# A change to a kernel

A Trainium2 kernel in raw Bass. Each change is traced through the code before it is run; then its result is given, and at the end why.

## The inputs

From the reference program:

~~~python
D_MODEL = 1024
BATCH = 1
SEQ = 256
DEPTH = 2
CTX_LEN = 256
GRID_W = 64
HEAD_DIM = 64
ROPE_BASE = 10000.0
EPS = 1e-6
CHUNK = 128
D_RET = D_MODEL // 2
D_MLSTM = D_MODEL // 2
H_RET = D_RET // HEAD_DIM
H_MLSTM = D_MLSTM // HEAD_DIM
CONV_W = 3
AB_IN = 4 * D_RET + 4 * D_MLSTM + 4 * H_MLSTM
AB_SPLITS = tuple(int(s) for s in np.cumsum([D_RET] * 4 + [D_MLSTM] * 4))
H_ATTN = D_MODEL // HEAD_DIM
H_KV = 4
GQA_G = H_ATTN // H_KV
WINDOW = 128
BLK = 128
ATTN_IN = D_MODEL + 2 * H_KV * HEAD_DIM
D_FF = ((8 * D_MODEL // 3 + 255) // 256) * 256
N_MIXERS = 2
N_LAYERS_A = (DEPTH + 1) // 2
N_LAYERS_B = DEPTH // 2
N_MOD = 6
MLA_HEADS = 16
Q_LORA = 512
KV_LORA = 256
QK_NOPE = 64
QK_ROPE = 32
V_HEAD = 64
ROPE_THETA = 10000.0
Q_BLOCK = 128
MASK_VALUE = -1e30
GDN_HEADS = 8
GDN_DK = 128
GDN_DV = 128
CONV_K = 4
CHUNK_2 = 64
D_FF_2 = 2816
N_EXPERTS = 8
TOP_K = 2
D_FF_EXPERT = 1408
MLA_IN = Q_LORA + KV_LORA + QK_ROPE
_drawn_inputs = setup_inputs
def setup_inputs(seed=0):
    out = dict(first_inputs(seed))
    for name, value in second_inputs(seed + 1).items():
        if name != "x":
            out[name + "_2"] = value
    return out
def setup_inputs(seed=0):
    import zlib
    import numpy as np
    out = dict(_drawn_inputs(seed))
    spreads = {}
    factors = {'norm_w': 3.653,
     'ret_norm_w': 6.27,
     'mlstm_conv_b': 8.0,
     'mlstm_norm_w': 8.0,
     'attn_q_norm_w': 8.0,
     'attn_k_norm_w': 8.0,
     'attn_sink': 8.0,
     'norm_mix_2': 2.932,
     'mla_q_norm_2': 7.936,
     'mla_kv_norm_2': 3.218,
     'gdn_out_norm_2': 10.787,
     'norm_ffn_2': 8.0}
    for name, (base, spread) in spreads.items():
        noise = np.random.default_rng([zlib.crc32(name.encode()), seed]).standard_normal(out[name].shape)
        drawn = base * np.exp(spread * noise) if base else spread * noise
        out[name] = __import__('jax').numpy.asarray(drawn.astype(out[name].dtype))
    for name, factor in factors.items():
        out[name] = (out[name] * factor).astype(out[name].dtype)
    return out
~~~

## The kernel

This version passes the check below. Parts that the changes do not touch are left out, as marked.

~~~python
import math
from contextlib import ExitStack, contextmanager
import concourse.bass as bass
from concourse import mybir
F32 = mybir.dt.float32
I32 = mybir.dt.int32
ALU = mybir.AluOpType
ACT = mybir.ActivationFunctionType
X = mybir.AxisListType.X
P = 128
D = 1024
KD = D // P
L = 256
T2 = 512
EPS = 1e-6
HD = 64
# ... lines 17 to 56 left out
class Count:
    def __init__(self):
        self.n, self.i, self.per = 0, None, 0
    def next(self):
        self.n += 1
        return self.n if self.i is None else self.i * self.per + self.n
    def ahead(self, k):
        return self.n - k if self.i is None else self.i * self.per + (self.n - k)
    def place(self, places):
        assert self.i is None or self.per % places == 0
        return (self.n - 1) % places
# ... lines 68 to 70 left out
        before = {}
# ... lines 72 to 78 left out
def build(nc, A, out, stop=99):
    ctx = ExitStack()
    with ctx:
# ... lines 82 to 101 left out
        xT = at(room(KD * T2), KD, T2)
        h0 = room(KD * T2)
        hT = at(h0, KD, T2)
# ... lines 105 to 114 left out
        rstd = at(room(T2), T2)
# ... lines 116 to 124 left out
        def const(name, rows=(0, P)):
            a, w = CONST[name]
            return at(const0 + a, w, rows=rows)
        ident = const("ident")
# ... lines 129 to 140 left out
        banks = ctx.enter_context(nc.psum_tensor("banks", [P, 8, 512], F32))
        PS = [banks[:, i, :] for i in range(8)]
# ... lines 143 to 150 left out
        def col(name, first=0, n=None):
            g, r, m = col_at[name]
            n = m - first if n is None else n
            return pack_cols[:, g, r + first:r + first + n]
        s = {}
        for name in (
            "const_loaded", "vectors_loaded", "x_loaded", "phase_loaded", "rows_loaded", "packs_turned", "packs_copied",
            "cond_ready", "x_turned", "x_copied", "panel_used", "ada_ready", "ada_taken", "gain_ready",
            "square_ready", "sum_ready", "mean_ready", "rstd_ready", "scaled", "h_ready",
# ... lines 160 to 162 left out
            "gates_split", "moved_ready", "moved_taken", "picks_ready", "most_ready", "acc_ready", "acc_step", "rows_ready", "out_stored",
            "strip_exped", "strip_made", "mix_rows_made", "mix_rows_stored", "floor_cleared", "floor_moved", "mix_cols_ready",
# ... lines 165 to 171 stand in the diff
            "g_scaled", "g_final_turned", "g_final",
            "tok_turned", "tok_copied", "sum_cleared",
# ... lines 174 to 185 left out
        xin = work(0, 4, D)
# ... lines 187 to 334 left out
        def _(sp):
            panels = Count()
            def load(k, n, halves):
                m = panels.next()
                place = panels.place(NSLOT)
                if panels.i is not None or panels.n > NSLOT:
                    sp.wait_ge(s["panel_used"], panels.ahead(NSLOT))
                dst = slot(place, k, n)
                for ks, ns, src in halves:
                    sp.dma_start(dst[:, ks, ns], src).then_inc(panel_loaded[place], 16)
# ... lines 345 to 370 left out
            for j, name in enumerate(("x", "ctx")):
                sp.dma_start(work(2 * j * D, 2, D), A[name].rearrange("a (t p) n -> p (a t) n", p=P)).then_inc(s["x_loaded"], 16)
# ... lines 373 to 375 left out
            if stop >= 1:
# ... lines 377 to 381 left out
                def spread_ctx(h):
                    sp.dma_start(mix_ctx[h], mix_rows[h:h + 1, 0:768].to_broadcast([P, 768])).then_inc(mix_loaded[h], 16)
                def spread_lat(h):
                    sp.dma_start(mix_lat[h][:, 0:768], mix_rows[h:h + 1, 768:1536].to_broadcast([P, 768])).then_inc(mix_loaded[8 + h], 16)
                    for d in range(2):
                        sp.dma_start(mix_lat[h][:, 768 + d * T2:768 + d * T2 + L],
                                     mix_rows[h:h + 1, 1536 + d * L:1792 + d * L].to_broadcast([P, L])).then_inc(mix_loaded[8 + h], 16)
# ... lines 389 to 423 left out
            if stop >= 8:
                gu = A["moe_w_gate_up_2"][0].rearrange("e (k p) n -> p (e k) n", p=P)
                dn = A["moe_w_down_2"][0].rearrange("e (k p) n -> p (e k) n", p=P)
                def load_expert(k, n, parts):
# ... lines 428 to 431 left out
                    for ks, src in parts:
                        sp.dma_start(dst[:, ks, :], src).then_inc(panel_loaded[place], 16)
                for e in range(NE):
                    for q in range(3):
                        w = T2 if q < 2 else 3 * P
                        for first in (0, FE):
                            load_expert(8, w, [(slice(k, k + 4), gu[:, e * KD + k:e * KD + k + 4, first + q * T2:first + q * T2 + w])
                                               for k in (0, 4)])
                    for q in range(2):
                        for parts in ((0, 3, 6), (6, 9, 11)):
                            load_expert(parts[2] - parts[0], T2,
                                        [(slice(a - parts[0], z - parts[0]), dn[:, e * KE + a:e * KE + z, q * T2:(q + 1) * T2])
                                         for a, z in zip(parts, parts[1:])])
            fin = work(0, 2, D)
            sp.wait_ge(s["final_copied"], 4)
            sp.dma_start(out.rearrange("a (t p) n -> p (a t) n", p=P), fin).then_inc(s["out_stored"], 16)
            sp.wait_ge(s["out_stored"], 16)
        @block.tensor
# ... lines 450 to 457 stand in the diff
                ins = nc.tensor.matmul(o, lhsT, rhs, start=start, stop=stop)
                if fresh[0]:
# ... lines 460 to 462 left out
            def turn(o, i):
                n = i.partition_size()
                return nc.tensor.transpose(o, i, ident[0:n, 0:n])
            def panel(k, n, beside=False):
                m = c["panels"]
# ... lines 468 to 470 left out
                if m.i is not None:
# ... lines 472 to 478 left out
            def await_(name, stream):
                pe.wait_ge(s[name], c[stream].next())
# ... lines 481 to 484 left out
            def ada(cond):
# ... lines 486 to 490 left out
                for j in range(2):
                    for k in range(8):
                        by = conds[:, cond + j, k:k + 1].to_broadcast([P, 32])
# ... lines 494 to 496 left out
            def ada_sum(nconds, acc=acc_t):
                m = c["panels"]
# ... lines 499 to 504 left out
                for j in range(nconds):
                    for a in range(4):
# ... lines 507 to 521 stand in the diff
                pending[:] = [parts]
            def block_ready(k):
                if pending:
                    pe.wait_ge(s["h_ready"], c["h"].n - pending[0] * (7 - k))
                    if k == 7:
                        pending.clear()
            def out_item():
                n = c["out"].next()
                if c["out"].i is not None or n > 2:
                    pe.wait_ge(s["out_taken"], c["out"].ahead(2))
                return PS[6 + c["out"].place(2)]
            def project_out(width, taken=None, steps=0, by="att_taken", src=hT):
                for n in range(2):
                    w = panel(8, 512)
                    for b in range(4):
                        bank = out_item()
                        for k in range(8):
                            if taken is not None and n == 0 and b == 0:
# ... lines 540 to 547 left out
            def project(w, lhs_cols, width, kb=8, src=None, rows=(0, P)):
                src = hT if src is None else src
# ... lines 550 to 555 left out
            def project_tok(w, tile, cols, width, kb=8, src=None):
                src = hT if src is None else src
# ... lines 558 to 652 left out
            for g, pack in enumerate(PACKS):
                n = sum(x for _, x in pack)
                last = turn(PS[6][:, g * P:g * P + n], pack_rows[0:n, g, :])
            last.then_inc(s["packs_turned"], 1)
            pe.wait_ge(s["x_loaded"], 32)
            for k in range(8):
                if k >= 4:
                    pe.wait_ge(s["x_copied"], k - 3)
                for t in range(4):
                    last = turn(PS[k % 4][:, t * P:(t + 1) * P], xin[:, t, k * P:(k + 1) * P])
# ... lines 663 to 666 left out
            pe.wait_ge(s["x_copied"], 8)
            if stop >= 1:
# ... lines 669 to 674 stand in the diff
                for n, kind in enumerate("fftfffft"):
                    w = panel(8, 512)
                    for b in range(4):
# ... lines 678 to 681 left out
                        if n == 2:
                            if b == 0:
                                pe.wait_ge(s["proj_taken"], 9)
                            for i in (b, 4 + b):
                                bank = proj_item()
                                nc.tensor.matmul(bank[:, 0:L], const("rot"), qk[:, i, 0:L], start=True, stop=True)\
# ... lines 688 to 721 left out
                def ret_sums(p):
                    pe.wait_ge(s["ret_squared"], p + 1)
                    nc.tensor.matmul(PS[6][0:12, :], const("half_sums")[:, 6 - 2 * p:18 - 2 * p], ret_sq[p % 2],
                                     start=False, stop=False, skip_group_check=True).then_inc(s["ret_summed"], 1)
# ... lines 726 to 745 left out
                pe.wait_ge(s["proj_taken"], c["proj"].n)
# ... lines 747 to 769 left out
                for k in range(8):
# ... lines 771 to 774 left out
                    for d in range(2):
                        for j in range(2):
                            g = 32 * (2 * j + d)
                            last = nc.tensor.matmul(bank[j * HD:(j + 1) * HD, d * L:(d + 1) * L],
                                                    ident[:, g + p:g + p + 1].to_broadcast([P, HD]),
                                                    inv_rows[:, half * L:(half + 1) * L], start=True, stop=True)
                    last.then_inc(s["y_spread"], 1)
                await_("rstd_ready", "root")
                for p in range(4):
                    head_rows(root_rows, 4 + 2 * p, p, proj_item())
                for p in range(4):
                    pe.wait_ge(s["y_squared"], p + 1)
                    last = nc.tensor.matmul(PS[4][0:12, :], const("half_sums")[:, 6 - 2 * p:18 - 2 * p], y_sq[:, p, :],
                                            start=False, stop=False, skip_group_check=True)
                last.then_inc(s["y_summed"], 1)
                await_("rstd_ready", "root")
                for p in range(4):
                    head_rows(root_rows, 4 + 2 * p, p, proj_item())
# ... lines 793 to 798 stand in the diff
                    if step < N:
                        if step >= 2:
# ... lines 801 to 813 left out
                            pe.wait_ge(s["att_taken"], first + n - 1)
                        weigh(n, PS[2 + n % 2]).then_inc(s["att_out"], 1)
# ... lines 816 to 821 stand in the diff
                    for b in range(4):
                        project(w, slice(b * P, (b + 1) * P), L)
                def square_sum(b):
# ... lines 825 to 830 left out
                    nc.tensor.matmul(o, const("halves"), i, start=True, stop=True).then_inc(s["proj_ready"], 1)
# ... lines 832 to 842 left out
                for b in range(10):
                    bank = proj_item()
                    i = a_q[:, b, :] if b < 8 else a_k2[:, b - 8, 0:L]
                    nc.tensor.matmul(bank[:, 0:L], const("rot"), i, start=True, stop=True).then_inc(s["proj_ready"], 1)
                await_("dve_for_pe", "dve")
                def score(n, bank):
                    for j in range(2):
                        r = slice(j * HD, (j + 1) * HD)
# ... lines 851 to 853 left out
                def turns_of(n, j, bank):
                    for t in range(4):
                        last = turn(bank[:, t * P:(t + 1) * P], a_prob[:, n % 3, j, t * P:(t + 1) * P])
                    return last
                def weigh(n, bank):
                    for t in range(4):
                        for j in range(2):
                            last = nc.tensor.matmul(bank[j * HD:(j + 1) * HD, 0:P], a_v[:, t, (n // 4) * HD:(n // 4 + 1) * HD],
                                                    a_turn[:, n % 2, j, t * P:(t + 1) * P], start=t == 0, stop=t == 3)
                    return last
                attention(16, 0, score, turns_of, weigh)
# ... lines 865 to 873 stand in the diff
                    project(w, slice(b * P, (b + 1) * P), L)
                w = panel(8, 288)
# ... lines 876 to 878 left out
                for first, blocks in ((0, 4), (4, 2)):
                    bank = proj_item()
                    for k in range(blocks):
                        await_("square_ready", "sq")
                        last = nc.tensor.matmul(bank[:, 0:L], const("ones"), a_sq[:, first + k, :], start=k == 0, stop=k == blocks - 1)
                    last.then_inc(s["proj_ready"], 1)
                bank = proj_item()
                pe.wait_ge(s["proj_taken"], c["proj"].n - 3)
                nc.tensor.matmul(bank[64:96, 0:L], const("rot32", (64, 96)), m_kr[64:96, :], start=True, stop=True)\
# ... lines 888 to 923 left out
                def turns_of_m(n, j, bank):
                    v = a_prob[:, n % 3, j, :]
                    turn(bank[:, 0:P], v[:, L:L + P])
                    turn(bank[:, P:L], v[:, 0:P])
                    return turn(bank[:, L:L + P], v[:, P:L])
                def weigh_m(n, bank):
                    for t, a, z in ((0, 0, L), (1, P, L)):
                        for j in range(2):
                            h = 2 * n + j
                            v = a_turn[:, n % 2, j, 0:L] if t == 0 else a_turn[:, n % 2, j, L:L + P]
                            last = nc.tensor.matmul(bank[j * HD:(j + 1) * HD, a:z], m_v[:, t, h * HD:(h + 1) * HD], v,
                                                    start=t == 0, stop=t == 1)
                    return last
                attention(8, 16, score_m, turns_of_m, weigh_m)
# ... lines 938 to 946 stand in the diff
                for j in range(2):
                    for k in range(8):
                        block_ready(k)
                        last = mm(bank[0:8, j * L:(j + 1) * L], w[:, k, 8 * j:8 * j + 8], hT[:, k, 0:L], k == 0, k == 7)
                last.then_inc(s["proj_ready"], 1)
                for n in range(6):
                    w = panel(8, 512)
                    for b in range(4):
                        project(w, slice(b * P, (b + 1) * P), L)
                        if (n, b) == (4, 3):
                            for q in range(2):
                                bank = proj_item()
                                for h in range(8):
# ... lines 960 to 963 left out
                                    last = nc.tensor.matmul(bank[0:8, 0:L], const("pick_row")[:, 7 - h:15 - h], g_sq[:, 8 * q + h, :],
# ... lines 965 to 979 left out
                for h in range(8):
# ... lines 981 to 984 left out
                    elif h in (4, 5):
                        pe.wait_ge(s["proj_taken"], c["proj"].n - 1)
# ... lines 987 to 1073 left out
                pe.wait_ge(s["proj_taken"], c["proj"].n)
# ... lines 1075 to 1110 left out
                            .then_inc(s["scan_ready"], 1)
                final_turn(4)
# ... lines 1113 to 1118 stand in the diff
                    for k in range(8):
                        block_ready(k)
                        last = mm(PS[7][:, t * NE:(t + 1) * NE], hT[:, k, t * P:(t + 1) * P], rw[:, k, :], k == 0, k == 7)
                last.then_inc(s["pe_for_dve"], 1)
                for n in range(4):
                    for b in range(4):
                        k = (n % 2) * 4 + b
                        last = turn(PS[n][:, b * P:(b + 1) * P], hT[:, k, (n // 2) * P:(n // 2 + 1) * P])
                    last.then_inc(s["tok_turned"], 1)
                await_("dve_for_pe", "dve")
                for t in range(2):
                    last = turn(PS[7][0:8, 128 + t * P:128 + (t + 1) * P], r_comb[:, t, :])
                last.then_inc(s["pe_for_dve"], 1)
                await_("dve_for_pe", "dve")
                for t in range(2):
                    turn(PS[7][:, 8 * t:8 * t + 8], r_row[:, 2, t * P:(t + 1) * P])
                turn(PS[7][0:1, 16:24], r_row[:, 1, L - 1:L]).then_inc(s["pe_for_dve"], 1)
# ... lines 1136 to 1184 left out
                def put_back(e, moved):
                    pe.wait_ge(s["moved_taken"], moved)
# ... lines 1187 to 1199 left out
                with pe.If(most <= CAP):
# ... lines 1201 to 1204 left out
                    for e in range(NE):
# ... lines 1206 to 1228 left out
                        for m in range(2):
                            bank = moved_item()
                            for first, end in ((0, 6), (6, KE)):
                                w = panel(end - first, T2)
                                if m == 0 and first == 0:
                                    pe.wait_ge(s["moved_taken"], c["moved"].n - (2 if e < NE - 1 else 1))
# ... lines 1235 to 1248 left out
                with pe.Else():
# ... lines 1250 to 1255 left out
                    for e in range(NE):
                        for q in range(6):
# ... lines 1258 to 1264 left out
                            for bank, w in ((PS[pl], both[0]), (PS[2 + pl], both[1])):
                                for b in range(nb):
                                    f = (2 * (q % 2) + b) * P
                                    for k in range(8):
                                        last = mm(bank[:, b * L:(b + 1) * L], w[:, k, f:f + P], hT[:, k, 0:L], k == 0, k == 7)
# ... lines 1270 to 1277 left out
                                    last = mm(bank[:, 0:L], of(k)[:, b * P:(b + 1) * P], e_act[:, k, :], k == 0, k == KE - 1)
                                last.then_inc(s["out_ready"], 1)
# ... lines 1280 to 1285 stand in the diff
                    n = 2 * t + half
                    for b in range(4):
                        last = turn(PS[n][:, b * P:(b + 1) * P], hT[:, half * 4 + b, t * P:(t + 1) * P])
                    last.then_inc(s["x_turned"], 1)
# ... lines 1290 to 1296 stand in the diff
                dve.wait_ge(s["dve_step"], c["step"].next())
            def await_(name, stream):
                dve.wait_ge(s[name], c[stream].next())
# ... lines 1300 to 1302 left out
            def scale(o, i, by, plus=None, op1=ALU.add):
                if plus is None:
                    return V.tensor_scalar(o, i, by, None, ALU.mult)
                return V.tensor_scalar(o, i, by, plus, ALU.mult, op1)
            def stt(o, a, sc, b, op0=ALU.mult, op1=ALU.add):
                return V.scalar_tensor_tensor(out=o, in0=a, scalar=sc, in1=b, op0=op0, op1=op1)
            def tt(o, a, b, op=ALU.mult):
                return V.tensor_tensor(o, a, b, op)
            def ada_steps(cond, nconds, acc, first, end):
                w = slot(c["panels"].place(NSLOT), 8, 512)
                for k in range(first, end):
                    if k:
                        dve.wait_ge(s["acc_step"], c["astep"].n)
# ... lines 1316 to 1326 left out
            def ada_acc(cond, nconds, acc=acc_t):
# ... lines 1328 to 1335 left out
                for k in range(8):
                    for j in range(nconds):
# ... lines 1338 to 1340 left out
                        else:
                            last = stt(acc[:, j, :], w[:, k, :], cc, acc[:, j, :])
                        if k < 7:
                            last.then_inc(s["acc_step"], 1)
                            c["astep"].next()
                    if k < 7:
                        dve.wait_ge(s["acc_step"], c["astep"].ahead(0))
                last.then_inc(s["acc_ready"], 1)
            def ada(bias, par, i, nconds=2):
# ... lines 1350 to 1353 left out
                link(tt(own, PS[4 + n.place(2)][:, 0:m * 32].rearrange("p (a r) -> p a r", a=m),
                        const("own_row").unsqueeze(1).to_broadcast([P, m, 32])))
                link(V.tensor_reduce(ada_cols[:, 0:m], own, X, ALU.add))
                cols = mod[:, par, bass.ds(i * 4, 4), 0:nconds] if not isinstance(i, int) else \
                    mod[:, par, i * 4:i * 4 + 4, 0:nconds]
# ... lines 1359 to 1371 stand in the diff
                if not final:
# ... lines 1373 to 1385 stand in the diff
                bank = PS[6 + n.place(2)]
                blk = lambda a, t: a[:, m, t] if isinstance(m, int) else a[:, bass.ds(m, 1), t].squeeze(1)
                for j in range(parts):
                    t = slice(j * L, (j + 1) * L)
                    if isinstance(m, int):
                        xv, gv = xT[:, m, t], mod[:, par, 24 * which + 16 + m, j:j + 1]
                    else:
                        xv = xT[:, bass.ds(m, 1), t]
                        gv = mod[:, par, bass.ds(m + (24 * which + 16), 1), j:j + 1]
                        xv, gv = xv.squeeze(1), gv.squeeze(1)
                    last = stt(xv, bank[:, t], gv, xv)
                last.then_inc(s["out_taken"], 1)
            def add_square(m, width, squares):
                c["nsq"].next()
                if 1 <= m < 7:
                    dve.wait_ge(s["norm_squared"], c["nsq"].n)
# ... lines 1402 to 1404 left out
                    else:
                        last.then_inc(s["norm_added"], 1)
# ... lines 1407 to 1412 left out
            def item(bank_only=False):
                await_("proj_ready", "proj")
                return PS[c["proj"].place(4)]
            def ffn(width, par, bias, cond, nconds, norm_of):
# ... lines 1417 to 1426 left out
                with turns(dve, 5, ada=(c["ada"], 2), gu=(c["gu"], 4 // nb), panels=(c["panels"], 4),
                           astep=(c["astep"], 14 * nconds), step=(c["step"], 4)) as i:
# ... lines 1429 to 1445 left out
            def ffn_blocks(blk, par, bias, cond, norm_of):
# ... lines 1447 to 1449 left out
                dve.wait_ge(s["h_ready"], c["scaled"].n)
# ... lines 1451 to 1515 left out
            for k in range(8):
                dve.wait_ge(s["x_turned"], k + 1)
                V.tensor_copy(xT[:, k, :], PS[k % 4][:, :]).then_inc(s["x_copied"], 1)
            dve.wait_ge(s["rows_loaded"], NROW * 16)
            V.tensor_scalar(lgam[:, 1, :], lgam[:, 0, :], 256.0, None, ALU.mult).then_inc(s["dve_for_act"], 1)
            V.tensor_scalar(lgam[:, 2, :], lgam[:, 0, :], -1.0, None, ALU.mult).then_inc(s["dve_for_act"], 1)
# ... lines 1522 to 1533 left out
            if stop >= 1:
# ... lines 1535 to 1555 left out
                def rotate(b):
                    bank = item()
                    rope(qk[:, b, 0:L], bank, rope_tmp).then_inc(s["proj_taken"], 1)
                    dve.wait_ge(s["proj_taken"], c["proj"].n)
# ... lines 1560 to 1582 left out
                for b in range(8):
# ... lines 1584 to 1595 left out
                    stt(y3[:, :, 0:L - 1], x3[:, :, 1:L], w(2), y3[:, :, 0:L - 1]).then_inc(s["proj_taken"], 1)
# ... lines 1597 to 1603 left out
                for t in range(4):
                    bank = item()
                    if t == 0:
                        dve.wait_ge(s["proj_taken"], c["proj"].n - 1)
# ... lines 1608 to 1639 left out
                V.reciprocal(inv_rows, floor).then_inc(s["den_ready"], 1)
# ... lines 1641 to 1653 left out
                def headed(b, name):
                    bank = item()
                    stt(mixed[:, b, :], bank[:, :], col(name, b % 4, 1), mixed[:, b, :], ALU.mult, ALU.mult).then_inc(s["proj_taken"], 1)
# ... lines 1657 to 1662 left out
                V.reciprocal(inv_rows[0:32, :], PS[4][0:32, :]).then_inc(s["mean_ready"], 1)
# ... lines 1664 to 1683 left out
            if stop >= 3:
# ... lines 1685 to 1689 left out
                def inverse(b0, b1):
                    V.reciprocal(a_sq[:, b0:b1, :], a_sq[:, b0:b1, :]).then_inc(s["mean_ready"], 1)
# ... lines 1692 to 1694 left out
                def q_normed(b0):
                    await_("rstd_ready", "rstd")
                    for b in range(b0, b0 + 4):
                        stt(a_q[:, b, :], a_q[:, b, :], col("attn_q_norm_w"), a_sq[:, b, :], ALU.mult, ALU.mult)
                for b in range(8):
                    bank = item()
                    scale(a_sq[:, b, :], bank[:, 0:L], 1.0 / HD, EPS).then_inc(s["proj_taken"], 1)
                dve.wait_ge(s["proj_taken"], c["proj"].n)
# ... lines 1703 to 1707 left out
                for b in range(2):
                    bank = item()
                    scale(sq2(b), bank[:, :], 1.0 / HD, EPS).then_inc(s["proj_taken"], 1)
                dve.wait_ge(s["proj_taken"], c["proj"].n)
# ... lines 1712 to 1716 left out
                for b in range(2):
                    await_("rstd_ready", "rstd")
                    last = stt(a_k2[:, b, :], a_k2[:, b, :], col("attn_k_norm_w"), sq2(b), ALU.mult, ALU.mult)
                last.then_inc(s["dve_for_pe"], 1)
                for b in range(10):
# ... lines 1722 to 1724 left out
                    dve.wait_ge(s["proj_taken"], c["proj"].n)
# ... lines 1726 to 1734 left out
                def most(n, bank):
                    pair, h, a = slice(2 * n, 2 * n + 2), n // 2 * 2, P - (n % 2) * P
# ... lines 1737 to 1741 left out
                def normed(n):
                    pair = slice(2 * n, 2 * n + 2)
# ... lines 1744 to 1753 left out
            if stop >= 5:
# ... lines 1755 to 1760 left out
                for j, n in ((0, Q_LORA), (1, KV_LORA)):
                    bank = item()
                    scale(a_rs[:, j, :], bank[:, 0:L], 1.0 / n, EPS).then_inc(s["proj_taken"], 1)
                dve.wait_ge(s["proj_taken"], c["proj"].n)
                V.reciprocal(a_rs[:, 0:2, :], a_rs[:, 0:2, :]).then_inc(s["mean_ready"], 1)
                await_("rstd_ready", "rstd")
# ... lines 1767 to 1796 left out
                dve.wait_ge(s["proj_taken"], c["proj"].n)
                V.tensor_copy(a_k[R, :, :], m_kr[R, :].unsqueeze(1).to_broadcast([32, 16, L]))
                def rotated(b):
# ... lines 1800 to 1803 left out
                    dve.wait_ge(s["proj_taken"], c["proj"].n - 1)
# ... lines 1805 to 1813 left out
                for h in range(16):
                    bank = item()
                    V.tensor_copy(a_k[0:HD, h, :], bank[0:HD, 0:L]).then_inc(s["proj_taken"], 1)
# ... lines 1817 to 1820 left out
                dve.wait_ge(s["proj_taken"], c["proj"].n)
# ... lines 1822 to 1843 left out
            if stop >= 7:
# ... lines 1845 to 1848 left out
                dve.wait_ge(s["proj_taken"], c["proj"].n)
# ... lines 1850 to 1855 left out
                    last = V.tensor_tensor_scan(g_cum[:, t * P:(t + 1) * P], const("ones", (0, 8)), g_raw[:, 1, t * P:(t + 1) * P],
                                                0.0, ALU.mult, ALU.add)
                link(last)
                by_t = lambda v: v.rearrange("p (t n) -> p t n", t=2)
                def norm_rows():
# ... lines 1861 to 1864 left out
                    dve.wait_ge(s["proj_taken"], c["proj"].n)
# ... lines 1866 to 1874 left out
                def tap(b):
# ... lines 1876 to 1881 left out
                    stt(acc[:, 3:L], bank[:, 0:L - 3], w(0), acc[:, 3:L]).then_inc(s["proj_taken"], 1)
# ... lines 1883 to 1954 left out
                def out_sums(g):
# ... lines 1956 to 1958 left out
                    V.reciprocal(rs, rs).then_inc(s["mean_ready"], 1)
                def out_scaled(g):
                    await_("rstd_ready", "rstd")
# ... lines 1962 to 1965 left out
                def out_turned(g):
                    for h in range(4 * g, 4 * g + 4):
                        dve.wait_ge(s["g_final_turned"], h + 1 if h >= 4 else (h | 1) + 1)
                        V.tensor_scalar(hT[:, h, 0:L], final_bank(h), col("gdn_out_norm_2"), None,
                                        ALU.mult).then_inc(s["g_final"], 1)
# ... lines 1971 to 1998 left out
            if stop >= 8:
# ... lines 2000 to 2021 left out
                tt(r_comb, s3, tot.unsqueeze(2).to_broadcast([P, 2, NE])).then_inc(s["dve_for_pe"], 1)
# ... lines 2023 to 2026 left out
                link(V.tensor_tensor_scan(count, const("ones", (0, 8))[:, 0:1].to_broadcast([8, L]), own, 0.0, ALU.mult, ALU.add))
# ... lines 2028 to 2051 left out
                with dve.If(most <= CAP):
# ... lines 2053 to 2063 left out
                    for m in range(8):
# ... lines 2065 to 2068 left out
                        stt(xv, moe_sum(m), mod[:, 1, 40 + m, 0:1], xv).then_inc(s["out_taken"], 1 if m else 8 * NE - 7)
                for n, x in c.items():
                    x.n, x.i, x.per = at_start[n]
                with dve.Else():
# ... lines 2073 to 2077 left out
                    with turns(dve, NE // 2, gu=(c["gu"], 12), out=(c["out"], 16), astep=(c["astep"], 12)) as i:
                        for j in range(2):
                            e = i * 2 + j
                            for q in range(6):
# ... lines 2082 to 2086 left out
                                tt(sv, sv, e_row[:, bass.ds(e, 1), :].to_broadcast([P, nb, L])).then_inc(s["acc_step"], 1)
                                dve.wait_ge(s["acc_step"], c["astep"].next())
# ... lines 2089 to 2093 left out
            dve.wait_ge(s["scaled"], c["scaled"].n)
            dve.nop().then_inc(s["dve_for_pe"], 1)
            for n in range(4):
                dve.wait_ge(s["x_turned"], 8 + n + 1)
# ... lines 2098 to 2104 stand in the diff
            def link(ins):
                ins.then_inc(s["act_step"], 1)
                act.wait_ge(s["act_step"], c["step"].next())
            def squares(width, dst):
                for k in range(KD):
# ... lines 2110 to 2112 left out
                        act.wait_ge(s["x_copied"], k + 1)
                    ac(dst[:, k, 0:width], xT[:, k, 0:width], ACT.Square).then_inc(s["norm_squared"], 1)
# ... lines 2115 to 2123 stand in the diff
                        v = hT[:, k, j * L:(j + 1) * L]
                        ac(v, v, ACT.Identity, bias=mod[:, par, 24 * which + k, j:j + 1]).then_inc(s["h_ready"], 1)
# ... lines 2126 to 2160 left out
            for g, r, src in vector_rows():
# ... lines 2162 to 2164 left out
                if src.shape[1] != P:
                    act.dma_start(pack_rows[r:r + 1, g, HD:P], src).then_inc(s["vectors_loaded"], 16)
            act.dma_start(at(phase0, NPHASE_A), A["phase_a"]).then_inc(s["phase_loaded"], 16)
            with nc.allow_non_contiguous_dma(reason="a few small vectors"):
                act.dma_start(lgam[:, 0, :], A["ret_log_gamma"].rearrange("a d h -> a (d h)").to_broadcast([P, 16])).then_inc(s["rows_loaded"], 16)
                act.dma_start(rowvec[:, 16:32], A["attn_sink"].to_broadcast([P, 16])).then_inc(s["rows_loaded"], 16)
# ... lines 2171 to 2177 left out
            if stop >= 1:
# ... lines 2179 to 2277 left out
                ac(root_rows[0:32, :], inv_rows[0:32, :], ACT.Sqrt).then_inc(s["rstd_ready"], 1)
# ... lines 2279 to 2282 left out
                await_("mean_ready", "mean")
                ac(root_rows[0:32, :], inv_rows[0:32, :], ACT.Sqrt).then_inc(s["rstd_ready"], 1)
# ... lines 2285 to 2334 left out
            if stop >= 5:
                norm(0, 0, 1)
                act.dma_start(pos[64:96, :].bitcast(I32), A["positions_2"].to_broadcast([32, L])).then_inc(s["rows_loaded"], 16)
# ... lines 2338 to 2341 left out
                await_("dve_for_act", "fa")
# ... lines 2343 to 2351 left out
            if stop >= 7:
                norm(1, 0, 1)
                act.dma_start(at(phase0, NPHASE_G), A["phase_g"]).then_inc(s["phase_loaded"], 16)
                await_("dve_for_act", "fa")
# ... lines 2356 to 2365 left out
                def spread_rows():
                    act.wait_ge(s["g_stored"], 16)
                    for h in range(8):
                        act.dma_start(g_pair[:, h, :, :, :].rearrange("p t a n -> p (t a n)"),
                                      decay_rows[h:h + 1, :].to_broadcast([P, T2])).then_inc(s["g_spread"], 16)
# ... lines 2371 to 2444 left out
            if stop >= 8:
                norm(1, 1, 1)
                await_("dve_for_act", "fa")
# ... lines 2448 to 2454 left out
                def moved(o, width):
                    await_("moved_ready", "moved")
                    ac(o, PS[2 + c["moved"].place(2)][:, 0:width], ACT.Copy).then_inc(s["moved_taken"], 1)
                def taken_bank():
                    await_("moved_ready", "moved")
# ... lines 2460 to 2463 left out
                def acts_turned(q):
# ... lines 2465 to 2472 left out
                    ac(o[:, 0:nb, HD:CAP], bank[:, L:L + 32 * nb].rearrange("p (b n) -> p b n", b=nb), ACT.Copy).then_inc(s["moved_taken"], 1)
                def silu(width):
# ... lines 2475 to 2478 left out
                with act.If(most <= CAP):
                    gathered(0)
                    moved(back[:, 0, :, :].rearrange("p a n -> p (a n)"), T2)
                    for e in range(NE):
# ... lines 2483 to 2490 left out
                        if e < NE - 1:
                            moved(back[:, 1 - e % 2, :, :].rearrange("p a n -> p (a n)"), T2)
# ... lines 2493 to 2497 left out
                with act.Else():
                    with turns(act, NE // 2, gu=(c["gu"], 12)):
                        for _ in range(2):
                            for q in range(6):
# ... lines 2502 to 2504 left out
                                pl = c["gu"].place(2)
# ... lines 2506 to 2512 stand in the diff
            def link(ins):
                ins.then_inc(s["pool_step"], 1)
                pool.wait_ge(s["pool_step"], step.next())
            if stop >= 1:
                pool.wait_ge(s["scaled"], 2 * KD)
                nc.gpsimd.memset(floor, 200.0).then_inc(s["floor_cleared"], 1)
                for h in range(8):
                    pool.wait_ge(s["strip_exped"], h + 1)
                    same, cross = strip(h, 0), strip(h, 1)
                    link(nc.gpsimd.tensor_tensor(same, same, strip_tmp[h % 2][0], ALU.mult))
                    nc.gpsimd.tensor_tensor(same[:, P:2 * P], same[:, P:2 * P], ident, ALU.add)
                    nc.gpsimd.tensor_tensor(cross, cross, strip_tmp[h % 2][1], ALU.add).then_inc(s["strip_made"], 1)
                for i in range(16):
                    pool.wait_ge(mix_loaded[i], 16 if i < 8 else 48)
                    e = mix_ctx[i] if i < 8 else mix_lat[i - 8]
                    for a, mask in ((0, "upto"), (4 * P, "from")):
                        v = e[:, a:a + L].rearrange("p (a t) -> p a t", a=2)
                        last = nc.gpsimd.tensor_tensor(v, v, const(mask).unsqueeze(1).to_broadcast([P, 2, P]), ALU.add)
# ... lines 2531 to 2537 stand in the diff
                    sums, summed = blk_s[i % 2], blk.sums(i)
# ... lines 2539 to 2547 left out
            for stage, scaled in enumerate((2 * KD, 6 * KD, 8 * KD)):
                if stage in FFN_BLOCKS:
                    sum_blocks(Blocks(stage), scaled)
            if stop >= 7:
# ... lines 2552 to 2556 left out
                for h in range(8):
                    v = g_pair[:, h, :, :, :].rearrange("p t a n -> p t (a n)")
                    nc.gpsimd.tensor_tensor(v, v, g_hide.unsqueeze(1).to_broadcast([P, 2, L]), ALU.add).then_inc(s["g_masked"], 1)
# ... lines 2560 to 2562 left out
                for g in range(2):
                    pool.wait_ge(s["g_compact"], g + 1)
                    m = slice(8 * g, 8 * g + 8)
                    for lev in range(1, 5):
                        nc.gpsimd.tensor_tensor(g_am[:, lev - 1, m, :], g_ac[:, m, :], g_mask[lev].unsqueeze(1).to_broadcast([P, 8, 32]),
                                                ALU.mult).then_inc(s["g_level_masked"], 1)
# ... lines 2569 to 2579 left out
def host_constants():
# ... lines 2581 to 2598 left out
    inv = (np.float32(10000.0) ** (-np.arange(n, dtype=np.float32) / np.float32(n))).astype(np.float32)
# ... lines 2600 to 2651 left out
~~~

## The check

Each version is built for the chip and then run in the instruction-level simulator with its race detector on. The run must end, and the outputs must be finite and agree with the reference within bounds. A version can fail by a data race, a semaphore race, a deadlock, NaN or inf, wrong values, a read of memory that it has not written, or a refusal by the build. The simulator fills memory that was never written with NaN and refuses most reads of bytes that still belong to an earlier tile. The race detector takes semaphore waits and drains, with what follows from them, as order. Queue order serves between TensorE's matmuls and transposes, except in the row-tile case below; on another engine it does not order a compute instruction's write after an earlier compute instruction's read, whatever the distance. It also counts as data races, when nothing orders them, two engines on one PSUM bank and 32-partition quadrant, reads included; two matmuls from different row tiles of one tiling mode into one bank and quadrant; and two Pool instructions in which different Q7 cores both read or both write the same 16 partitions, the cores being counted from each operand's start partition. A wait on an engine's compute instruction covers its earlier compute instructions. Most reads of SBUF or PSUM bytes last written under another tensor's name are refused, padding included.

## Change 1, to the kernel above

~~~diff
--- before.py
+++ after.py
@@ -165,7 +165,7 @@
             "mix_masked", "mix_exped", "unit_scored", "unit_weighed", "unit_valued", "num_taken", "ret_squared", "ret_summed",
             "den_ready", "y_spread", "y_scaled", "y_ready", "y_squared", "y_gated", "y_summed",
             "att_scored", "att_maxed", "att_exped", "att_normed", "att_turned", "att_copied", "att_out", "att_taken",
-            "norm_squared", "norm_added",
+            "norm_squared", "norm_added", "norm_meaned", "norm_rooted", "norm_spread",
             "g_rows_ready", "g_stored", "g_spread", "g_masked", "g_decayed", "g_cols_turned", "g_cols_ready", "g_end_ready", "g_summed", "g_logs", "g_grown", "g_keyed",
             "g_paired", "g_compact", "g_level_masked", "g_turned", "g_u", "g_u_copied", "g_w", "g_diag", "g_half", "g_inverted",
             "g_tok_turned", "g_tok_copied", "scan_ready", "scan_u0", "scan_s", "scan_r", "scan_u1", "scan_out", "scan_squared",
@@ -450,8 +450,7 @@
         def _(pe):
             c = {n: Count() for n in ("panels", "ada", "gu", "out", "proj", "sq", "h", "sum", "dve", "act", "pool",
                                       "score", "exp", "turn", "o", "ret", "inv", "acc", "moved", "picks", "nsq", "nadd")}
-            c["root"] = Count()
-            c["root"].n = 1
+            c["root"], c["rooted"] = Count(), Count()
             fresh, held = [0], [0]
             last_panel = [0]
             def mm(o, lhsT, rhs, start=True, stop=True):
@@ -507,15 +506,23 @@
                         last = mm(quarter(bank, j, a), const("ones")[:, 0:32], columns(acc[:, j, :], a))
                 last.then_inc(s["ada_ready"], 1)
             def norm_sum(width, src=hT, added=True):
-                m = c["nsq"]
+                m, tiles = c["nsq"], width // P
                 if added:
                     await_("norm_added", "nadd")
+                nc.tensor.matmul(PS[3][:, 0:tiles], const("ones", (HD, P)), const("ident", (HD, P))[:, 0:tiles], start=True, stop=True)
                 for k in (0, 7) if added else range(KD):
                     if k or not added:
                         pe.wait_ge(s["norm_squared"], m.n + k + 1)
-                    last = nc.tensor.matmul(PS[3][:, 0:width], const("ones"), src[:, k, 0:width], start=k == 0, stop=k == KD - 1)
+                    for i in range(tiles):
+                        last = nc.tensor.matmul(PS[3][:, i:i + 1], src[:, k, i * P:(i + 1) * P], const("ones")[:, 0:1],
+                                                start=False, stop=k == KD - 1, skip_group_check=True)
                 last.then_inc(s["sum_ready"], 1)
                 m.n += KD
+            def norm_spread(width):
+                await_("norm_rooted", "rooted")
+                for i in range(width // P):
+                    nc.tensor.matmul(PS[6 + i // 2][:, i % 2 * P:i % 2 * P + P], rstd[:, i:i + 1].to_broadcast([P, P]), ident,
+                                     start=True, stop=True).then_inc(s["norm_spread"], 1)
             pending = []
             def await_h(parts):
                 c["h"].n += 8 * parts
@@ -669,6 +676,7 @@
                 norm_sum(T2, added=False)
                 for _ in range(2):
                     ada(0)
+                norm_spread(T2)
                 await_h(2)
                 w = panel(8, 32)
                 project(w, slice(0, 32), T2, rows=(0, 32))
@@ -793,6 +801,7 @@
                 project_out(T2, c["proj"].n - 8, 1, "proj_taken", mixed)
             if stop >= 2:
                 norm_sum(T2, squares_t)
+                norm_spread(T2)
                 ffn(T2, 2, Blocks(0))
             def attention(N, first, score, turns_of, weigh):
                 for step in range(N + 3):
@@ -816,6 +825,7 @@
             TC, OT = [0], [16]
             if stop >= 3:
                 norm_sum(T2)
+                norm_spread(T2)
                 await_h(2)
                 for _ in range(2):
                     w = panel(8, 512)
@@ -865,9 +875,11 @@
                 project_out(L, 0, 2)
             if stop >= 4:
                 norm_sum(L, squares_t)
+                norm_spread(L)
                 ffn(L, 1)
             if stop >= 5:
                 norm_sum(L)
+                norm_spread(L)
                 await_h(1)
                 w = panel(8, 512)
                 for b in range(4):
@@ -938,9 +950,11 @@
                 project_out(L, 16, 1)
             if stop >= 6:
                 norm_sum(L, squares_t)
+                norm_spread(L)
                 ffn(L, 1)
             if stop >= 7:
                 norm_sum(L)
+                norm_spread(L)
                 await_h(1)
                 w = panel(8, 16)
                 bank = proj_item()
@@ -1113,6 +1127,7 @@
                 project_out(L, 0, 1, "g_final")
             if stop >= 8:
                 norm_sum(L, squares_t)
+                norm_spread(L)
                 await_h(1)
                 fresh[0], held[0] = held[0], 0
                 for t in range(2):
@@ -1280,6 +1295,7 @@
                         fresh[0], held[0] = held[0], 0
                         mm(PS[5][0:1, 0:8], const("ones")[:, 0:1], const("ones")[:, 0:8])
             norm_sum(L, added=False)
+            norm_spread(L)
             await_("dve_for_pe", "dve")
             for t in range(2):
                 for half in range(2):
@@ -1290,7 +1306,7 @@
         @block.vector
         def _(dve):
             c = {n: Count() for n in ("ada", "gu", "out", "proj", "sum", "rstd", "scaled", "dve", "act", "pe", "score", "exp",
-                                      "turn", "o", "fa", "inv", "step", "st", "ot", "silu", "masked", "pair", "panels", "astep", "nsq")}
+                                      "turn", "o", "fa", "inv", "step", "st", "ot", "silu", "masked", "pair", "panels", "astep", "nsq", "spread")}
             V = nc.vector
             def link(ins):
                 ins.then_inc(s["dve_step"], 1)
@@ -1359,13 +1375,11 @@
                 bc = bias[:, bass.ds(i * 4, 4)] if not isinstance(i, int) else bias[:, i * 4:i * 4 + 4]
                 tt(cols, ada_cols[:, 0:m].rearrange("p (j b) -> p b j", j=nconds),
                    bc.unsqueeze(2).to_broadcast([P, 4, nconds]), ALU.add).then_inc(s["ada_taken"], 1)
-            def mean(bank, width, n, where=None, add=EPS):
-                where = rstd if where is None else where
-                link(scale(where[:, 0:width], bank[:, 0:width], 1.0 / n, add))
-                V.reciprocal(where[:, 0:width], where[:, 0:width]).then_inc(s["mean_ready"], 1)
             def norm(par, which, weight, parts, final=False, between=()):
                 await_("sum_ready", "sum")
-                mean(PS[3], parts * L, D)
+                tiles = 2 * parts
+                link(scale(rstd[:, 0:tiles], PS[3][:, 0:tiles], 1.0 / D, EPS))
+                V.reciprocal(rstd[:, 0:tiles], rstd[:, 0:tiles]).then_inc(s["norm_meaned"], 1)
                 for i in between:
                     ada(col("ada_b", 0, 48), 0, i)
                 dve.wait_ge(s["ada_taken"], c["ada"].n)
@@ -1373,13 +1387,16 @@
                     nw = weight.unsqueeze(2).to_broadcast([P, KD, parts])
                     link(stt(gain[:, :, 0:parts], mod[:, par, 24 * which + 8:24 * which + 16, 0:parts], 1.0, nw,
                              ALU.add, ALU.mult))
-                await_("rstd_ready", "rstd")
+                dve.wait_ge(s["norm_spread"], c["spread"].n + 2)
                 for k in range(KD):
                     for j in range(parts):
+                        if k == 0 and j:
+                            dve.wait_ge(s["norm_spread"], c["spread"].n + tiles)
                         t = slice(j * L, (j + 1) * L)
                         g = weight[:, k:k + 1] if final else gain[:, k, j:j + 1]
-                        stt(hT[:, k, t], xT[:, k, t], g, rstd[:, t], ALU.mult, ALU.mult).then_inc(s["scaled"], 1)
+                        stt(hT[:, k, t], xT[:, k, t], g, PS[6 + j][:, 0:L], ALU.mult, ALU.mult).then_inc(s["scaled"], 1)
                         c["scaled"].next()
+                c["spread"].n += tiles
             def add_out(par, which, parts, m):
                 n = c["out"]
                 await_("out_ready", "out")
@@ -2098,7 +2115,7 @@
                 V.tensor_copy(work(0, 2, D)[:, n // 2, (n % 2) * 512:(n % 2 + 1) * 512], PS[n][:, :]).then_inc(s["final_copied"], 1)
         @block.scalar
         def _(act):
-            c = {n: Count() for n in ("gu", "out", "proj", "mean", "scaled", "h", "fa", "exp", "max", "turn", "o", "tr", "pair", "step", "moved")}
+            c = {n: Count() for n in ("gu", "out", "proj", "mean", "scaled", "h", "fa", "exp", "max", "turn", "o", "tr", "pair", "step", "moved", "norms")}
             ac = lambda o, i, f, **k: nc.scalar.activation(o, i, f, **k)
             def await_(name, stream):
                 act.wait_ge(s[name], c[stream].next())
@@ -2115,9 +2132,12 @@
             def root(v, width=None):
                 await_("mean_ready", "mean")
                 ac(v, v, ACT.Sqrt).then_inc(s["rstd_ready"], 1)
+            def norm_root(tiles):
+                await_("norm_meaned", "norms")
+                ac(rstd[:, 0:tiles], rstd[:, 0:tiles], ACT.Sqrt).then_inc(s["norm_rooted"], 1)
             def norm(par, which, parts):
                 squares(parts * L, squares_t if which else hT)
-                root(rstd[:, 0:parts * L])
+                norm_root(2 * parts)
                 for k in range(KD):
                     for j in range(parts):
                         await_("scaled", "scaled")
@@ -2506,7 +2526,7 @@
                                 ac(e_silu[:, pl, 0:nb * L], PS[pl][:, 0:nb * L], ACT.Silu).then_inc(s["silu_ready"], 1)
                 c["out"].n += 64
             squares(L, hT)
-            root(rstd[:, 0:L])
+            norm_root(2)
         @block.gpsimd
         def _(pool):
             step = Count()
@@ -2531,7 +2551,7 @@
                     last.then_inc(s["mix_masked"], 1)
             def sum_blocks(blk, scaled):
                 G = nc.gpsimd
-                pool.wait_ge(s["scaled"], scaled + 1)
+                pool.wait_ge(s["h_ready"], scaled + blk.width // 32)
                 for i in range(1, 11):
                     m = blk.first + 2 * i
                     w = slot(m % NSLOT, 8, 512)
~~~

### Trace

1. Hunks in order.
- Semaphore list: adds `norm_meaned`, `norm_rooted`, `norm_spread`.
- PE counters: `root` now starts at 0, and `rooted` is new.
- `norm_sum`: an opening matmul into `PS[3][:, 0:tiles]`, then one-column matmuls per 128 tokens. New `norm_spread` writes banks 6 and 7.
- Nine PE call sites gain `norm_spread`.
- DVE: counter `spread` is new and `mean` is removed. `norm` works on `rstd[:, 0:tiles]` and reads `PS[6 + j]`.
- ACT: `norm_root(tiles)` replaces `root(rstd...)`, also at the end.
- Pool: `sum_blocks` waits on `h_ready` instead of `scaled`.

2. Arithmetic of `norm_sum`. The stationary operand is `src[:, k, i*P:(i+1)*P]` and the moving operand is a ones column. Output row m of column i is therefore the sum over features of token i*128+m. T2 gives 4 columns and L gives 2. The scale by 1/D, plus EPS, reciprocal and Sqrt give the token's rstd in `rstd[m, i]`.

3. Does the opener give zero? It contracts rows 64..127 of ones with `const("ident", (HD, P))[:, 0:tiles]`. Identity columns 0..3 have their ones in rows 0..3, so rows 64..127 hold zeros. The output is 0 on 128 partitions, and `start=True` clears the bank's bits, then sets those of columns 0..3. Each later `start=False` matmul then adds, as the Trainium skill's PSUM page states for set bits. Using one opener avoids the trap of four column groups each clearing the bank's bits.

4. Is the opener legal and ordered? Both operands start at partition 64 with 64 rows. The next matmuls use all 128 rows, so they belong to another tiling mode, not to another row tile of the same mode. They share array rows 64..127 with the opener. The check's rule names row tiles of one mode, so this pair falls outside it.

5. Does the opener overwrite a bank 3 still being read? With `added=True`, the old k=0 matmul also ran straight after `norm_added`, so the timing is unchanged. With `added=False` the opener now precedes the `norm_squared` wait. First call: bank 3 was read by the DVE copies k=3 and 7, and `pe.wait_ge(s["x_copied"], 8)` stands just above. Final call, If branch: ACT reads banks 2 and 3 through `moved`. The last expert's down products are needed by `put_back`, whose first line waits on `moved_taken`. Its call arguments are not printed. Else branch: the up product in `PS[2 + pl]` must be consumed to form `e_act`, which the down matmuls read. Part of that wait is not printed, but the data need it.

6. Arithmetic of `norm_spread`. `rstd[:, i:i+1].to_broadcast([P, P])` against `ident` gives out[m, n] = rstd[n, i]. Tile i goes to bank 6+i//2, columns (i%2)*128. Tokens 0..255 are in `PS[6][:, 0:256]` and tokens 256..511 in `PS[7][:, 0:256]`. DVE reads `PS[6 + j][:, 0:L]` for t = j*L onward, which matches. The second tile's `start=True` clears bits, not the data of the first.

7. Waits of the spread. First norm: `c["spread"].n` is 0, so DVE waits for 2, reads bank 6, then at k=0, j=1 waits for 4 before bank 7. PE may write bank 7 while DVE reads bank 6, but those are different banks. The second norm waits 6 and 8, the third 10 and 12. The L norms add 2 each: 14, 16, and so on. PE adds `width // P` increments, equal to `tiles`.

8. Are earlier readers of banks 6 and 7 finished? PE waits on `norm_rooted`. That ACT instruction followed a wait on `norm_meaned`, a DVE instruction behind every earlier `add_out`. Earlier DVE and ACT reads are thus both covered.

9. Who writes banks 6 and 7 next while DVE still multiplies? Projection items use `PS[...place(4)]`, banks 0..3, and ada uses 4 and 5. `out_item` comes after a complete `block_ready(7)`, which waits for the full `h_ready`, hence for all `scaled`. The router in stage 8 is the sharp case: it starts `PS[7]` at k=0 with `h_ready` only at n-7. That norm has parts=1, so only bank 6 is being read. The overlap does not arise.

10. `rstd` hazards. DVE's next write follows its wait on the last `norm_spread`, so PE's reads are over. The scale-to-reciprocal pair is separated by `link`, and ACT waits on `norm_meaned`.

11. Renumbered waits. `rstd_ready` formerly got 1 from the first norm, and PE's two stage-1 waits were 2 and 3. Now the two `root_rows` Sqrt increments give 1 and 2, and PE waits 1 and 2. `mean_ready` loses the same norm increment on the DVE side and ACT's `mean` step with it. On DVE the removed `await_("rstd_ready", "rstd")` matches the removed increment. Hidden absolute counts cannot be checked.

12. Cycle question in stage 1: PE runs `norm_sum`, two adas, then `norm_spread`. DVE signals `norm_meaned` before the `between` adas and waits for the spread only after them. ACT needs only `norm_meaned`. Every wait points backward. In the other stages the spread directly follows the sum.

13. Pool wait. Stage 0: 16 + 512//32 = 32, which is `h_ready` after two T2 norms. Stage 1: 48 + 8 = 56; stage 2: 64 + 8 = 72. Norm totals are 16, 32, 48, 56, 64, 72, so each target is reached. The wait needs only DVE, ACT and the PE spread, which precede the ffn. It is later than the old `scaled + 1`, so it drops no order.

14. Operand rules. `stt` has one SBUF tensor, one PSUM tensor and a pointer scalar, so a single PSUM tensor input. Matmul outputs stay in one bank with N of 1, 4 or 128. Other callers of `mean` would lie in unprinted lines; the printed statistics use inline `scale` and `V.reciprocal`.

15. Forecast: no fault was found. The riskiest new access is the spread's use of banks 6 and 7, closed by `await_("norm_rooted", "rooted")` before the write and `block_ready(7)` after it. Second is the early opener on bank 3 at the end, closed by `put_back`'s `moved_taken` wait and the need for `e_act`. The version is expected to pass.

Verdict before the run: it passes the check (chance of passing: 79 in 100).

### Result

The version passed the check. It also gave the right result on a Trainium2 chip.

## Why change 1 passed

A near version failed with a data race:

~~~text
PsumBankConflict: PSUM bank conflict (core 0): DVE READ(banks) and the earlier PE WRITE(banks) both use PSUM bank 6, partitions 0-31, and nothing orders them: the earlier instruction is PE instruction #329 and engine DVE is only synchronized with PE instructions through #327.
Prior Instruction I-1131 :  PE Matmult out=[dt.float32@banks_set+3456:[[4096, 128], [1, 128]]] in=[dt.float32@mem_set+24576:[[53200, 128], [1, 128]], dt.float32@mem_set+29127:[[53200, 128], [0, 128]]] start_tensor_calc=True stop_tensor_calc=True tile_size=(128, 128) tile_position=(0, 0)  update:S[norm_spread]++1
[cut]
~~~

From that version to this one:

~~~diff
--- before.py
+++ after.py
@@ -522,5 +522,5 @@
                 await_("norm_rooted", "rooted")
                 for i in range(width // P):
-                    nc.tensor.matmul(PS[6][:, i * P:(i + 1) * P], rstd[:, i:i + 1].to_broadcast([P, P]), ident,
+                    nc.tensor.matmul(PS[6 + i // 2][:, i % 2 * P:i % 2 * P + P], rstd[:, i:i + 1].to_broadcast([P, P]), ident,
                                      start=True, stop=True).then_inc(s["norm_spread"], 1)
             pending = []
@@ -1395,5 +1395,5 @@
                         t = slice(j * L, (j + 1) * L)
                         g = weight[:, k:k + 1] if final else gain[:, k, j:j + 1]
-                        stt(hT[:, k, t], xT[:, k, t], g, PS[6][:, t], ALU.mult, ALU.mult).then_inc(s["scaled"], 1)
+                        stt(hT[:, k, t], xT[:, k, t], g, PS[6 + j][:, 0:L], ALU.mult, ALU.mult).then_inc(s["scaled"], 1)
                         c["scaled"].next()
                 c["spread"].n += tiles
~~~

The easiest place to break is the 512-token norm, where DVE starts on two finished tiles while PE still spreads the other two. DVE first waits for `c["spread"].n + 2`; PE then still owes tiles 2 and 3. The target `PS[6 + i // 2][:, i % 2 * P:i % 2 * P + P]` puts those in bank 7, while the j=0 multiply reads `PS[6 + j][:, 0:L]` in bank 6. Before the first j=1 read, DVE waits for `c["spread"].n + tiles`.

The near version wrote all four tiles to `PS[6][:, i * P:(i + 1) * P]`. Its message names PE #329, whose output offset 3456 equals 6*512 + 384: bank 6, the fourth tile. DVE was synchronized only through #327, which fits a wait for two of four increments. The DVE instruction is not named; likely it is the first j=0 `stt` reading `PS[6][:, t]`.

The columns were disjoint, but the deciding rule goes by bank and quadrant. The check states it, the message applies it, and the Trainium skill's PSUM page measures that TensorE writes against VectorE accesses raise `PSUM_COLLISION` even at disjoint columns. The near version on a chip: not run. The present version was right on a chip.

The trace in hindsight. The forecast was right. Step 7 decided it: it counted 2 then 4 increments and saw "PE may write bank 7 while DVE reads bank 6, but those are different banks", the very point the near version lacks.

Step 14 is false in "N of 1, 4 or 128": the opener spans `tiles` columns, and width L gives 256 // 128 = 2, so N is 1, 2, 4 or 128. Nothing depends on it.

Step 5 rested on unprinted `put_back` arguments and an unprinted wait in the Else branch; step 9 on left-out parts of the projections; steps 11 and 14 on unseen absolute counts and other callers of `mean`. The pass shows no fault from these on the path that was run; which branch of `most <= CAP` ran is not shown.

To carry over. When a consumer starts on partial results in PSUM after a partial semaphore count, check that the producer's remaining writes go to another bank or quadrant, or are ordered after the consumer's read; disjoint columns of one bank are not enough.
